# A change to a kernel

A Trainium2 kernel in Tile. Each change is traced through the code before it is run; then its result is given, and at the end why.

## The inputs

From the reference program:

~~~python
D_MODEL = 1024
BATCH = 1
SEQ = 512
DEPTH = 2
RET_HEADS = 8
RET_DK = 64
RET_DV = 128
RET_CHUNK = 128
RET_THETA = 10000.0
DSA_HEADS = 8
DSA_DIM = 64
ROT_DIM = DSA_DIM // 4
ROPE_THETA = 500000.0
IDX_HEADS = 4
IDX_DIM = 64
TOPK_MAX = 256
Q_BLOCK = 128
RWKV_HEADS = 8
RWKV_DIM = 64
DECAY_LORA = 64
AAA_LORA = 64
GATE_LORA = 128
RWKV_GN_EPS = 64e-5
D_FF = 2816
RMS_EPS = 1e-6
NEG_INF = -1e30
N_BRANCH = 3
RET_WIDTH = RET_HEADS * RET_DV
DSA_WIDTH = DSA_HEADS * DSA_DIM
RWKV_WIDTH = RWKV_HEADS * RWKV_DIM
RET_SIZES = (RET_HEADS * RET_DK, RET_HEADS * RET_DK, RET_HEADS * RET_DV, RET_HEADS * RET_DV)
DSA_SIZES = (DSA_HEADS * DSA_DIM, DSA_DIM, DSA_DIM, IDX_HEADS * IDX_DIM, IDX_DIM, IDX_HEADS)
RWKV_SIZES = (RWKV_WIDTH, RWKV_WIDTH, RWKV_WIDTH, DECAY_LORA, AAA_LORA, GATE_LORA)
GATE_COLS = N_BRANCH * D_MODEL
GROUP_SIZES = (sum(RET_SIZES), sum(DSA_SIZES), sum(RWKV_SIZES), GATE_COLS)
N_IN = sum(GROUP_SIZES)
_drawn_inputs = setup_inputs
def setup_inputs(seed: int = 0) -> dict:
    key = jax.random.key(seed)
    ks = iter(jax.random.split(key, 32))
    L, D = DEPTH, D_MODEL
    def normal(shape, scale):
        return jax.random.normal(next(ks), shape, jnp.float32) * scale
    def gain(shape):
        return 1.0 + normal(shape, 0.02)
    decay_base = jnp.tile(jnp.linspace(-6.0, 1.0, RWKV_DIM, dtype=jnp.float32), RWKV_HEADS)
    return {
        'x': normal((BATCH, SEQ, D), 1.0),
        'norm_ffa': gain((L, D)),
        'ffa_w_in': normal((L, D, 2 * D_FF), D ** -0.5),
        'ffa_w_out': normal((L, D_FF, D), D_FF ** -0.5),
        'norm_mix': gain((L, D)),
        'w_in': normal((L, D, N_IN), D ** -0.5),
        'rwkv_mu': jax.random.uniform(next(ks), (L, sum(RWKV_SIZES)), jnp.float32, 0.05, 0.95),
        'rwkv_w0': decay_base[None, :] + normal((L, RWKV_WIDTH), 0.1),
        'rwkv_w2': normal((L, DECAY_LORA, RWKV_WIDTH), 0.1 * DECAY_LORA ** -0.5),
        'rwkv_a0': normal((L, RWKV_WIDTH), 0.1),
        'rwkv_a2': normal((L, AAA_LORA, RWKV_WIDTH), 0.5 * AAA_LORA ** -0.5),
        'rwkv_g2': normal((L, GATE_LORA, RWKV_WIDTH), GATE_LORA ** -0.5),
        'rwkv_k_k': 0.85 + normal((L, RWKV_WIDTH), 0.02),
        'rwkv_k_a': 1.0 + normal((L, RWKV_WIDTH), 0.02),
        'rwkv_r_k': normal((L, RWKV_HEADS, RWKV_DIM), 0.1),
        'rwkv_ln_w': gain((L, RWKV_WIDTH)),
        'rwkv_ln_b': normal((L, RWKV_WIDTH), 0.02),
        'p_ret': normal((L, RET_WIDTH, D), RET_WIDTH ** -0.5),
        'p_dsa': normal((L, DSA_WIDTH, D), DSA_WIDTH ** -0.5),
        'p_rwkv': normal((L, RWKV_WIDTH, D), RWKV_WIDTH ** -0.5),
        'w_out': normal((L, D, D), D ** -0.5),
        'norm_ffb': gain((L, D)),
        'ffb_w_in': normal((L, D, 2 * D_FF), D ** -0.5),
        'ffb_w_out': normal((L, D_FF, D), D_FF ** -0.5),
        'norm_final': gain((D,)),
    }
def setup_inputs(seed=0):
    import zlib
    import numpy as np
    out = dict(_drawn_inputs(seed))
    spreads = {}
    factors = {'norm_ffa': 3.083,
     'rwkv_w2': 8.0,
     'rwkv_a0': 3.303,
     'rwkv_k_k': 23.832,
     'rwkv_k_a': 5.677,
     'rwkv_ln_w': 21.695,
     'rwkv_ln_b': 20.966,
     'norm_ffb': 4.545,
     'norm_final': 8.14}
    for name, (base, spread) in spreads.items():
        noise = np.random.default_rng([zlib.crc32(name.encode()), seed]).standard_normal(out[name].shape)
        drawn = base * np.exp(spread * noise) if base else spread * noise
        out[name] = __import__('jax').numpy.asarray(drawn.astype(out[name].dtype))
    for name, factor in factors.items():
        out[name] = (out[name] * factor).astype(out[name].dtype)
    return out
~~~

## The kernel

This version passes the check below. Parts that the changes do not touch are left out, as marked.

~~~python
from collections import deque
from contextlib import ExitStack, contextmanager
import concourse.bass as bass
import numpy as np
from concourse import mybir
P = 128
F32 = mybir.dt.float32
F32R = mybir.dt.float32r
I32 = mybir.dt.int32
BF16 = mybir.dt.bfloat16
AF = mybir.ActivationFunctionType
ALU = mybir.AluOpType
T = 512
D = 1024
KC = 8
DFF = 2816
NF = DFF // P
class Core:
    def __init__(self, tc, ctx):
        self.tc, self.nc, self.ctx = tc, tc.nc, ctx
        self.n = 0
        self.work, self.urgent, self.between = iter(()), deque(), True
        self.early = deque()
        self.level = {"rec": 0, "split": 200000, "norm": 400000, "late": 800000}
        pool = lambda n, **kw: ctx.enter_context(tc.tile_pool(name=n, bufs=1, **kw))
        self.psp = pool("psp", space=bass.MemoryType.PSUM)
        self.cp = pool("cp")
        self.wp = pool("wp")
        self.xp = pool("xp")
        self.dp = pool("dp", space=bass.MemoryType.DRAM)
    def nm(self, s):
        self.n += 1
        return f"{s}_{self.n}"
    def ps(self, tag="f"):
        return self.psp.tile([P, T], F32, tag=tag, name=self.nm("ps" + tag), bufs={"d": 4, "r": 2, "f": 2}[tag])
    def dram(self, sh, tag, bufs=1):
        return self.dp.tile(sh, F32, tag=tag, name=self.nm(tag), bufs=bufs)
    def split(self, x, hi, lo):
        self.nc.scalar.activation(hi, x, AF.Copy)
        self.nc.vector.tensor_tensor(out=lo, in0=x, in1=hi.bitcast(F32), op=ALU.subtract)
    def load(self, src, n):
        raw = self.wp.tile([P, T], F32, tag="raw", name=self.nm("raw"), bufs=4)
        self.nc.sync.dma_start(raw[:, :n], src)
        return raw
    def wslot(self, src, n):
        raw = self.early.popleft() if self.early else self.load(src, n)
        hi = self.wp.tile([P, T], F32R, tag="whi", name=self.nm("whi"), bufs=3)
        lo = self.wp.tile([P, T], F32R, tag="wlo", name=self.nm("wlo"), bufs=3)
        with self.at("split"):
            self.split(raw[:, :n], hi[:, :n], lo[:, :n])
        return hi, lo
    @contextmanager
    def at(self, level):
        s, self.tc.cur_priority = self.tc.cur_priority, self.level[level]
        yield
        self.level[level], self.tc.cur_priority = self.tc.cur_priority, s
    def fill(self, n=None, after=None):
        with ExitStack() as es:
            es.enter_context(self.at("norm"))
            if after:
                es.enter_context(self.tc.issue_after(after.ins))
            while n != 0 and (self.urgent or n):
                g = self.urgent[0] if self.urgent and self.between else self.work
                try:
                    new = next(g)
                except StopIteration:
                    if g is self.work:
                        break
                    self.urgent.popleft()
                    continue
                if g is self.work:
                    self.between = new
                if new == "wait":
                    break
                if n and not new:
                    n -= 1
    def turn(self, out, x):
        return self.nc.tensor.transpose(out, x, self.ident)
    def run(self, gen):
        while True:
            try:
                next(gen)
            except StopIteration as e:
                return e.value
    def mm3(self, out, a, b, start, stop):
        nc = self.nc
        (ah, al), (bh, bl) = a, b
        nc.tensor.matmul(out, ah, bh, start=start, stop=False)
        yield
        nc.tensor.matmul(out, ah, bl, start=False, stop=False)
        yield
        nc.tensor.matmul(out, al, bh, start=False, stop=stop)
        yield
    def dense(self, w, x):
        yield True
        pt = self.ps("d")
        n = len(x)
        for s0 in range(0, n, 4):
            nk = min(4, n - s0)
            hi, lo = self.wslot(w[:, s0:s0 + nk, :].rearrange("p k f -> p (k f)"), nk * P)
            for k in range(nk):
                f = slice(k * P, k * P + P)
                yield from self.mm3(pt, (hi[:, f], lo[:, f]), x[s0 + k], s0 + k == 0, s0 + k == n - 1)
        return pt
    def dense_tok(self, w, n, evac):
        yield True
        pts = [self.ps("d") for _ in range(4)]
        for k in range(KC):
            hi, lo = self.wslot(w[:, k, :], n)
            xh, xl = self.xg[k]
            for t in range(4):
                f = slice(t * P, t * P + P)
                yield from self.mm3(pts[t][:, :n], (xh[:, f], xl[:, f]), (hi[:, :n], lo[:, :n]), k == 0, k == KC - 1)
        for t in range(4):
            evac(t, pts[t][:, :n])
    def rsqrt(self, x, sh, p, tag):
        nc = self.nc
        y = p.tile(sh, F32, tag=tag + "y", name=self.nm(tag), bufs=1)
        t = p.tile(sh, F32, tag=tag + "t", name=self.nm(tag), bufs=1)
        nc.vector.tensor_scalar(out=y.bitcast(I32), in0=x.bitcast(I32), scalar1=-0.5, scalar2=float(0x5F3759DF),
                                op0=ALU.mult, op1=ALU.add)
        for _ in range(3):
            nc.vector.tensor_tensor(out=t, in0=y, in1=y, op=ALU.mult)
            nc.vector.scalar_tensor_tensor(out=t, in0=t, scalar=-0.5, in1=x, op0=ALU.mult, op1=ALU.mult)
            nc.vector.scalar_tensor_tensor(out=y, in0=t, scalar=1.5, in1=y, op0=ALU.add, op1=ALU.mult)
        return y
    def prep(self, x, c, gi, p):
        nc = self.nc
        g = self.gains[:, gi, c:c + 1]
        hi = self.xp.tile([P, T], F32R, tag=f"xh{c}", name=self.nm("xh"))
        lo = self.xp.tile([P, T], F32R, tag=f"xl{c}", name=self.nm("xl"))
        nc.scalar.activation(hi, x, AF.Copy, scale=g)
        nc.vector.scalar_tensor_tensor(out=lo, in0=x, scalar=g, in1=hi.bitcast(F32), op0=ALU.mult, op1=ALU.subtract)
        if c == 0:
            self.xg = []
        self.xg.append((hi, lo))
        self.square(x, c, p)
    def square(self, x, c, p):
        nc = self.nc
        sq = p.tile([P, T], F32, tag="sq", name=self.nm("sq"), bufs=2)
        nc.scalar.activation(sq, x, AF.Square)
        if 0 < c < KC - 1:
            nc.gpsimd.tensor_tensor(out=sq, in0=sq, in1=self.ssq[0], op=ALU.add)
        self.ssq = [self.ssq[0], sq] if c == KC - 1 else [sq]
    def rstd(self, p, keep=True):
        nc = self.nc
        pt = self.ps()
        for i, sq in enumerate(self.ssq):
            for t in range(4):
                nc.tensor.matmul(pt[:, 4 * i + t:4 * i + t + 1], sq[:, t * P:(t + 1) * P], self.ones[:, :1], start=True, stop=True)
        ms = p.tile([P, 4], F32, tag="ms", name=self.nm("ms"))
        nc.vector.tensor_scalar(out=ms, in0=pt[:, :4], scalar1=1.0 / D, scalar2=1e-6, op0=ALU.mult, op1=ALU.add)
        nc.vector.scalar_tensor_tensor(out=ms, in0=pt[:, 4:8], scalar=1.0 / D, in1=ms, op0=ALU.mult, op1=ALU.add)
        self.rs = self.rsqrt(ms, [P, 4], self.xp, "rs")
        pb = self.ps()
        for t in range(4):
            self.turn(pb[:, t * P:t * P + P], self.rs[:, t:t + 1].to_broadcast([P, P]))
        if not keep:
            return pb
        self.rb = self.xp.tile([P, T], F32, tag="rb", name=self.nm("rb"))
        nc.scalar.activation(self.rb, pb, AF.Copy)
    def ffn(self, xT, w_in, w_out, out_cb, done):
        nc, tc = self.nc, self.tc
        with tc.tile_pool(name=self.nm("ffn"), bufs=1, reuse_waits="tile") as fp:
            tl = lambda tag, bufs=1, dt=F32: fp.tile([P, T], dt, tag=tag, name=self.nm(tag), bufs=bufs)
            act = []
            for j in range(NF):
                pg, pu = self.run(self.dense(w_in[j], self.xg)), self.run(self.dense(w_in[NF + j], self.xg))
                g, u, s = tl("g", 2), tl("u", 2), tl("s", 2)
                nc.vector.tensor_tensor(out=g, in0=pg, in1=self.rb, op=ALU.mult)
                nc.scalar.activation(s, g, AF.Tanh, scale=0.5)
                nc.vector.scalar_tensor_tensor(out=s, in0=s, scalar=1.0, in1=g, op0=ALU.add, op1=ALU.mult)
                nc.vector.tensor_tensor(out=u, in0=pu, in1=self.rb, op=ALU.mult)
                nc.gpsimd.tensor_tensor(out=u, in0=s, in1=u, op=ALU.mult)
                hi, lo = tl(f"ah{j}", dt=F32R), tl(f"al{j}", dt=F32R)
                self.split(u, hi, lo)
                act.append((hi, lo))
            for o in range(KC):
                pt = self.run(self.dense(w_out[o], act))
                nc.vector.scalar_tensor_tensor(out=xT[o], in0=pt, scalar=0.25, in1=xT[o], op0=ALU.mult, op1=ALU.add)
                out_cb(o, fp)
            done(fp)
C0 = float(np.exp(np.float64(-0.5)))
MU, W0, A0, KK, KA, RK, LNW, LNB, NPAR = 0, 14, 18, 22, 26, 30, 34, 38, 42
FZ, FV, FD, FB, FE = 11, 38, 29, 5, 46
FP = 12, 11, 11, 15
FM = 6, 0, 2, 7
FC = 4, 4, 3, 5
FF = 0, 7, 15, 15
F0 = 56
class Rwkv:
    def __init__(self, K, pool, par, w2a2, g2, cst, y_out):
        self.K, self.nc, self.tc, self.p = K, K.nc, K.tc, pool
        self.cst, self.y_out = cst, y_out
        self.gate, self.done, self.late = None, False, False
        nc = self.nc
        self.par = self.t("par", [P, NPAR])
        nc.sync.dma_start(self.par, par)
        raw = self.t("tha")
        nc.sync.dma_start(raw, w2a2)
        self.wa = self.stack(raw)
        self.g2 = self.t("g2")
        nc.sync.dma_start(self.g2, g2)
        self.bones = self.t("bones", [P, P], dt=F32R)
        nc.vector.tensor_copy(self.bones, cst["bones"])
        self.omm = self.t("omm", [P, 14])
        nc.vector.tensor_scalar(out=self.omm, in0=self.par[:, MU:MU + 14], scalar1=-1.0, scalar2=1.0, op0=ALU.mult, op1=ALU.add)
        self.hwa = self.t("hwa", [P, 8])
        nc.vector.tensor_scalar(out=self.hwa, in0=self.par[:, W0:W0 + 8], scalar1=0.5, scalar2=None, op0=ALU.mult)
        self.hka = self.t("hka", [P, 4])
        nc.vector.tensor_scalar(out=self.hka, in0=self.par[:, KA:KA + 4], scalar1=0.5, scalar2=None, op0=ALU.mult)
        self.oka = self.t("oka", [P, 4])
        nc.vector.tensor_scalar(out=self.oka, in0=self.hka, scalar1=-1.0, scalar2=1.0, op0=ALU.mult, op1=ALU.add)
        self.nkk = self.t("nkkc", [P, 4])
        nc.vector.tensor_scalar(out=self.nkk, in0=self.par[:, KK:KK + 4], scalar1=-1.0, scalar2=None, op0=ALU.mult)
        self.mt, self.zo = self.t("mt", [P, 8, P]), self.t("zo", [P, 8, P])
        for h in range(2):
            s, o = slice(64 * h, 64 * h + 64), slice(64 - 64 * h, 128 - 64 * h)
            nc.gpsimd.memset(self.mt[s, :, o], 0.0)
            nc.gpsimd.memset(self.zo[s, :, s], 0.0)
    def t(self, tag, sh=(P, T), bufs=1, dt=F32):
        return self.p.tile(list(sh), dt, tag=tag, name=self.K.nm(tag), bufs=bufs)
    def stack(self, x):
        nc, r = self.nc, []
        for h in range(2):
            s, o = slice(64 * h, 64 * h + 64), slice(64 - 64 * h, 128 - 64 * h)
            y = self.t(f"stack{h}", dt=F32R)
            nc.scalar.activation(y[s], x[s], AF.Copy)
            nc.vector.tensor_tensor(out=y[o], in0=x[s], in1=y[s].bitcast(F32), op=ALU.subtract)
            r.append(y)
        return r
    def wide(self, h, ch):
        nc, s, z = self.nc, slice(64 * h, 64 * h + 64), self.K.ps("r")
        nc.tensor.matmul(z, self.wa[h][:, ch], self.lh[h], start=True, stop=False)
        self.mm = nc.tensor.matmul(z, self.wa[h][s, ch], self.ll[s], start=False, stop=True)
        return z
    def shift(self, b, ps, out):
        nc = self.nc
        with self.K.at("rec"):
            pt = self.t("P", [P, T + 1], bufs=2)
            nc.gpsimd.memset(pt[:, 0:1], 0.0)
            nc.vector.tensor_tensor(out=pt[:, 1:], in0=ps, in1=self.K.rb, op=ALU.mult)
            nc.scalar.activation(out, pt[:, 1:], AF.Copy, scale=self.omm[:, b:b + 1])
            nc.vector.scalar_tensor_tensor(out=out, in0=pt[:, :T], scalar=self.par[:, MU + b:MU + b + 1], in1=out,
                                           op0=ALU.mult, op1=ALU.add)
    def lora(self, blk):
        nc = self.nc
        la, self.sg = self.t("bc"), self.t("sg")
        self.lh, self.ll = [self.t(f"lh{h}", dt=F32R) for h in range(2)], self.t("ll", dt=F32R)
        self.shift(12, (yield from blk(12)), la)
        self.shift(13, (yield from blk(13)), self.sg)
        with self.K.at("rec"):
            nc.scalar.activation(la[0:64, :], la[0:64, :], AF.Tanh)
            for h in range(2):
                s = slice(64 * h, 64 * h + 64)
                for o in (slice(0, 64), slice(64, 128)):
                    nc.scalar.activation(self.lh[h][o], la[s], AF.Copy)
                nc.vector.tensor_tensor(out=self.ll[s], in0=la[s], in1=self.lh[h][s].bitcast(F32), op=ALU.subtract)
            nc.scalar.activation(self.sg, self.sg, AF.Tanh, scale=0.5)
            nc.gpsimd.tensor_scalar(out=self.sg, in0=self.sg, scalar1=0.5, scalar2=0.5, op0=ALU.mult, op1=ALU.add)
    def front(self, p, blk):
        r, k, v = (self.t(n) for n in "rkv")
        for b, x in ((4 + p, k), (p, r), (8 + p, v)):
            self.shift(b, (yield from blk(b)), x)
        self.rkv = r, k, v
    def pairs(self, blk):
        K = self.K
        K.run(self.lora(blk))
        K.run(self.front(0, blk))
        self.blk = blk
        K.fill(F0)
        nxt = self.next(0)
        for p in range(4):
            d = nxt
            K.fill(FM[p])
            with K.at("rec"):
                self.chain(d)
            K.fill()
            if p < 3:
                nxt = self.next(p + 1)
                self.late = p == 2
            with K.at("rec"):
                self.post(d)
        self.done = True
    def next(self, p):
        with self.K.at("rec"), ExitStack() as es:
            if self.gate:
                es.enter_context(self.tc.issue_after(self.gate.ins))
            d = self.front2(p, *self.rkv)
            self.mid(d)
            return d
    def front2(self, p, r, k, v):
        nc, K, c = self.nc, self.K, self.cst
        par = self.par
        col = lambda a, i=p: a[:, i:i + 1]
        v3 = lambda a: a.rearrange("p (c t) -> p c t", c=8)
        ch = slice(p * P, (p + 1) * P)
        zw = self.wide(0, ch)
        cum = self.t("cum", [P, 8, 65])
        nc.scalar.activation(cum[:, :, 0], zw[:, 0:8], AF.Copy, scale=0.0)
        nc.scalar.activation(cum[:, :, 1:], v3(zw), AF.Tanh, scale=0.5, bias=col(self.hwa))
        nc.gpsimd.tensor_scalar(out=cum[:, :, 1:], in0=cum[:, :, 1:], scalar1=0.5, scalar2=0.5, op0=ALU.mult, op1=ALU.add)
        cf = cum.rearrange("p c t -> p (c t)")
        nc.vector.tensor_tensor_scan(out=cf, data0=c["rmask"], data1=cf, initial=0.0, op0=ALU.mult, op1=ALU.add)
        E = self.t("E", [P, 8, 65])
        nc.vector.scalar_tensor_tensor(out=E, in0=cum[:, :, 64:65].to_broadcast([P, 8, 65]), scalar=-0.5, in1=cum,
                                       op0=ALU.mult, op1=ALU.add)
        Ei = self.t("cum", [P, 8, 65])
        nc.scalar.activation(Ei, E, AF.Exp, scale=C0)
        nc.scalar.activation(E, E, AF.Exp, scale=-C0)
        gch = self.t("gch", [P, 8])
        nc.vector.tensor_tensor(out=gch[:, 0:7], in0=E[:, 0:7, 64], in1=E[:, 1:8, 64], op=ALU.mult)
        za = self.wide(1, ch)
        K.fill(FF[p], self.mm)
        tha = self.t("tha")
        nc.scalar.activation(tha, za, AF.Tanh, scale=0.5, bias=col(self.hwa, 4 + p))
        kh = self.t("kh")
        nc.vector.tensor_scalar(out=kh, in0=tha, scalar1=col(self.hka), scalar2=col(self.oka), op0=ALU.mult, op1=ALU.add)
        nc.gpsimd.tensor_tensor(out=kh, in0=kh, in1=k, op=ALU.mult)
        sq = self.t("rsq")
        nc.scalar.activation(sq, k, AF.Square, scale=par[:, KK + p:KK + p + 1])
        pss = K.ps("r")
        for i in range(4):
            mm = nc.tensor.matmul(pss[:, 2 * i:2 * i + 2], sq[:, i * P:(i + 1) * P], c["ind2"], start=True, stop=True)
        K.fill(FF[p], mm)
        s8 = self.t("s8", [P, 8])
        nc.vector.tensor_scalar(out=s8, in0=pss[:, :8], scalar1=1e-24, scalar2=None, op0=ALU.max)
        inv = K.rsqrt(s8, [P, 8], self.p, "kkr")
        bc = self.t("bc", [P, 8, 64])
        nc.vector.tensor_copy(bc, inv[:, :, None].to_broadcast([P, 8, 64]))
        bcf = bc.rearrange("p (i h) d -> p i (h d)", h=2)
        psi = K.ps("r")
        for i in range(4):
            mm = K.turn(psi[:, i * P:(i + 1) * P], bcf[:, i, :])
        K.fill(FF[p], mm)
        kkn = self.t("bc")
        nc.vector.scalar_tensor_tensor(out=kkn, in0=k, scalar=col(self.nkk), in1=psi, op0=ALU.mult, op1=ALU.mult)
        bt = self.t("rsq")
        nc.vector.scalar_tensor_tensor(out=bt, in0=r, scalar=par[:, RK + p:RK + p + 1], in1=kh, op0=ALU.mult, op1=ALU.mult)
        psb = K.ps("r")
        bh, bl = (self.t("P", bufs=2, dt=F32R) for _ in range(2))
        nc.scalar.activation(bh, bt, AF.Copy)
        nc.gpsimd.tensor_tensor(out=bl, in0=bt, in1=bh.bitcast(F32), op=ALU.subtract)
        nc.tensor.matmul(psb, self.bones, bh, start=True, stop=False)
        mm = nc.tensor.matmul(psb, self.bones, bl, start=False, stop=True)
        K.fill(FF[p], mm)
        bv = self.t("bv", bufs=2)
        nc.vector.tensor_tensor(out=bv, in0=v, in1=psb, op=ALU.mult)
        nc.vector.scalar_tensor_tensor(out=tha, in0=tha, scalar=1.0, in1=kkn, op0=ALU.add, op1=ALU.mult)
        st = [self.t("stk0", [P, 8, P]), self.t("stk1", [P, 8, P])]
        bk = self.t("bk", [P, 8, P])
        for h in range(2):
            q = slice(64 * h, 64 * h + 64)
            o0, o1 = (slice(0, 64), slice(64, 128)) if h == 0 else (slice(64, 128), slice(0, 64))
            nc.vector.scalar_tensor_tensor(out=bk[q, :, o0], in0=v3(tha)[q], scalar=-0.5, in1=Ei[q, :, 1:], op0=ALU.mult, op1=ALU.mult)
            nc.gpsimd.tensor_tensor(out=bk[q, :, o1], in0=v3(kh)[q], in1=Ei[q, :, 1:], op=ALU.mult)
            nc.vector.tensor_tensor(out=st[h][q, :, o0], in0=v3(kkn)[q], in1=E[q, :, 0:64], op=ALU.mult)
            nc.gpsimd.tensor_tensor(out=st[h][q, :, o1], in0=v3(r)[q], in1=E[q, :, 1:65], op=ALU.mult)
        return dict(p=p, v=v, bv=bv, st=st, bk=bk, gch=gch)
    def mid(self, d):
        nc, K, c = self.nc, self.K, self.cst
        st, bk, v = d["st"], d["bk"], d["v"]
        zo, nb = self.zo, self.t("kh", [P, 8, 64])
        for q in range(2):
            for h in range(2):
                s = slice(64 * h, 64 * h + 64)
                o = slice(64 - 64 * h, 128 - 64 * h)
                z = K.ps("r")
                for i in range(4):
                    ck = 4 * q + i
                    zl = nc.tensor.matmul(z[:, i * P:(i + 1) * P], bk[s, ck, :], st[h][s, ck, :], start=True, stop=True)
                K.fill(FZ, zl)
                z3 = z.rearrange("p (i t) -> p i t", i=4)
                mk = c["zmask"][:, h, None, :].to_broadcast([P, 4, P])
                cs = slice(4 * q, 4 * q + 4)
                nc.vector.tensor_tensor(out=nb[s, cs, :], in0=z3[s, :, s], in1=mk[s, :, s], op=ALU.mult)
                nc.vector.tensor_tensor(out=zo[s, cs, o], in0=z3[s, :, o], in1=mk[s, :, o], op=ALU.mult)
                nc.vector.tensor_tensor(out=st[h][o, cs, :], in0=z3[o], in1=mk[o], op=ALU.mult)
        with self.tc.issue_after(zl.ins):
            bt = d["bt"] = self.t("bkt", [P, 8, P])
            for q in range(2):
                pt = K.ps("r")
                for i in range(4):
                    K.turn(pt[:, i * P:(i + 1) * P], bk[:, 4 * q + i, :])
                nc.scalar.activation(bt[:, 4 * q:4 * q + 4, :], pt.rearrange("p (c t) -> p c t", c=4), AF.Copy)
            sv = d["sv"] = [self.t("sv0", [P, 8, 64]), self.t("sv1", [P, 8, 64])]
            pv = K.ps("r")
            for i in range(4):
                self.gate = K.turn(pv[:, i * P:(i + 1) * P], v[:, i * P:(i + 1) * P])
            pv4 = pv.rearrange("p (i h d) -> p i h d", i=4, h=2)
            for h in range(2):
                o = slice(64 - 64 * h, 128 - 64 * h)
                for par in range(2):
                    src = pv4[64 * par:64 * par + 64, :, h, :]
                    nc.scalar.activation(sv[h].rearrange("p (i e) d -> p i e d", e=2)[o, :, par, :], src, AF.Copy)
                nc.gpsimd.memset(sv[h][64 * h:64 * h + 64, 0, :], 0.0)
        if d["p"] < 3:
            K.urgent.append(self.front(d["p"] + 1, self.blk))
        K.fill(FV, self.gate)
        dn = K.dram([4, 8, 32, 32], "dn", 2)
        N = self.t("N", [P, 32, 32])
        for h in range(2):
            for b in range(2):
                src = nb[64 * h + 32 * b:64 * h + 32 * b + 32, :, 32 * b:32 * b + 32]
                nc.sync.dma_start(dn[2 * h + b].rearrange("c s t -> s c t"), src)
        nc.sync.dma_start(N, dn.rearrange("b c s t -> (b c) s t")[None].to_broadcast([4, 32, 32, 32]))
        X = self.t("cum", [P, 8, 32])
        tmp = self.t("E", [P, 8 * 31])
        nc.sync.dma_start(X, c["idg"])
        FI, pz = FP[d["p"]], K.ps("r")
        for u in range(31):
            n, w = u // 4 + 1, 31 - u
            tv = tmp[:, :n * w].rearrange("p (s j) -> p s j", s=n)
            nc.gpsimd.tensor_tensor(out=tv, in0=X[:, 0:n, u:u + 1].to_broadcast([P, n, w]),
                                    in1=N[:, u:u + 1, u + 1:].to_broadcast([P, n, w]), op=ALU.mult)
            nc.gpsimd.tensor_tensor(out=X[:, 0:n, u + 1:], in0=X[:, 0:n, u + 1:], in1=tv, op=ALU.add)
            if FI and (u % 4 == 3 or u == 30):
                pace = nc.tensor.matmul(pz[:, u:u + 1], K.ident, X[:, 0, u + 1:u + 2], start=True, stop=True)
                K.fill(FI if u < 30 else FD, pace)
        dx = K.dram([4, 8, 32, 32], "dx", 2)
        nc.sync.dma_start(dx.rearrange("b c (i g) t -> g (b c) i t", g=4), X)
        mt = self.mt
        m1 = self.t("m1", [P, 8, 32])
        for h in range(2):
            a = 64 * h
            for b in range(2):
                nc.sync.dma_start(mt[a + 32 * b:a + 32 * b + 32, :, a + 32 * b:a + 32 * b + 32], dx[2 * h + b].rearrange("c s t -> s c t"))
            nc.vector.transpose(m1[a:a + 32].rearrange("p c t -> p (c t)"), mt[a:a + 32, :, a:a + 32])
            nc.gpsimd.memset(mt[a + 32:a + 64, :, a:a + 32], 0.0)
        pc = K.ps("r")
        cc = m1
        for a in (0, 64):
            for ck in range(8):
                mm = nc.tensor.matmul(pc[a + 32:a + 64, ck * 32:ck * 32 + 32], nb[a:a + 32, ck, 32:64], m1[a:a + 32, ck, :],
                                      start=True, stop=True)
        K.fill(2 * FB, mm)
        for a in (0, 64):
            nc.scalar.activation(cc[a + 32:a + 64], pc[a + 32:a + 64, :256].rearrange("p (c t) -> p c t", c=8), AF.Copy)
        for a in (0, 64):
            for ck in range(8):
                mm = nc.tensor.matmul(pc[a:a + 32, ck * 32:ck * 32 + 32], cc[a + 32:a + 64, ck, :], mt[a + 32:a + 64, ck, a + 32:a + 64],
                                      start=True, stop=True)
        K.fill(2 * FB, mm)
        for a in (0, 64):
            nc.scalar.activation(mt[a:a + 32, :, a + 32:a + 64], pc[a:a + 32, :256].rearrange("p (c t) -> p c t", c=8), AF.Copy)
    def chain(self, d):
        nc, K = self.nc, self.K
        st, bt, sv, gch = (d[x] for x in ("st", "bt", "sv", "gch"))
        Y = d["Y"] = self.t("Y", [P, 8, 64])
        half = lambda h: (slice(64 * h, 64 * h + 64), slice(64 - 64 * h, 128 - 64 * h))
        for ck in range(8):
            a = K.ps("r")
            a3 = a.rearrange("p (n h d) -> p n h d", n=4, h=2)
            for h in range(2):
                mm = nc.tensor.matmul(a3[:, 0, h, :], st[h][:, ck, :], sv[h][:, ck, :], start=True, stop=True)
            K.fill(FC[d["p"]], mm)
            X = self.t("cx", [P, P], bufs=2)
            nc.vector.tensor_copy(X, a[:, :P])
            uv = self.t("uv", [P, 2, 64], bufs=2)
            uvf = uv.rearrange("p h d -> p (h d)")
            for h in range(2):
                s, o = half(h)
                nc.gpsimd.tensor_copy(uv[o, h, :], sv[h][o, ck, :])
            mm = nc.tensor.matmul(a[:, 2 * P:3 * P], self.mt[:, ck, :], X, start=True, stop=True)
            K.fill(FC[d["p"]], mm)
            for h in range(2):
                s, o = half(h)
                nc.vector.tensor_copy(uv[s, h, :], a3[s, 2, h, :])
            if ck < 7:
                B = self.t("cb", [P, 64], bufs=2)
                for h in range(2):
                    s, o = half(h)
                    nc.vector.tensor_scalar(out=B[s], in0=sv[h][s, ck, :], scalar1=gch[s, ck:ck + 1], scalar2=None, op0=ALU.mult)
                nc.tensor.matmul(a[:, P:2 * P], bt[:, ck, :], uvf, start=True, stop=True)
                for h in range(2):
                    s, o = half(h)
                    nc.vector.scalar_tensor_tensor(out=sv[h][s, ck + 1, :], in0=a3[s, 1, h, :], scalar=gch[s, ck:ck + 1], in1=B[s],
                                                   op0=ALU.mult, op1=ALU.add)
            mm = nc.tensor.matmul(a[:, 3 * P:], self.zo[:, ck, :], uvf, start=True, stop=True)
            K.fill(FC[d["p"]] if ck < 7 else FE, mm)
            for h in range(2):
                s, o = half(h)
                nc.vector.tensor_tensor(out=Y[o, ck, :], in0=a3[o, 3, h, :], in1=X[o, s], op=ALU.add)
    def post(self, d):
        nc, K, p = self.nc, self.K, d["p"]
        Y, par = d["Y"], self.par
        m = self.t("gm", [P, 8])
        nc.vector.tensor_reduce(out=m, in_=Y, axis=mybir.AxisListType.X, op=ALU.add)
        nc.vector.tensor_scalar(out=m, in0=m, scalar1=-1.0 / 64, scalar2=None, op0=ALU.mult)
        nc.vector.tensor_tensor(out=Y, in0=Y, in1=m[:, :, None].to_broadcast([P, 8, 64]), op=ALU.add)
        q = self.t("rsq").rearrange("p (c d) -> p c d", c=8)
        nc.scalar.activation(q, Y, AF.Square)
        nc.vector.tensor_reduce(out=m, in_=q, axis=mybir.AxisListType.X, op=ALU.add)
        nc.vector.tensor_scalar(out=m, in0=m, scalar1=1.0 / 64, scalar2=64e-5, op0=ALU.mult, op1=ALU.add)
        rs = K.rsqrt(m, [P, 8], self.p, "gnr")
        nc.vector.tensor_tensor(out=Y, in0=Y, in1=rs[:, :, None].to_broadcast([P, 8, 64]), op=ALU.mult)
        y = self.t("bc")
        y3 = y.rearrange("p (c t) -> p c t", c=8)
        for q in range(2):
            pt = K.ps("r")
            for ck in range(4):
                last = K.turn(pt[0:64, ck * P:ck * P + P], Y[:, 4 * q + ck, :])
            for h in range(2):
                s = slice(64 * h, 64 * h + 64)
                src = pt.rearrange("p (c t) -> p c t", c=4)[0:64, :, 64 - 64 * h:128 - 64 * h]
                nc.vector.tensor_scalar(out=y3[s, 4 * q:4 * q + 4, :], in0=src, scalar1=par[s, LNW + p:LNW + p + 1],
                                        scalar2=par[s, LNB + p:LNB + p + 1], op0=ALU.mult, op1=ALU.add)
        nc.gpsimd.tensor_tensor(out=y, in0=y, in1=d["bv"], op=ALU.add)
        pg = K.ps("r")
        with self.tc.issue_after(last.ins):
            nc.tensor.matmul(pg, self.g2[:, p * P:(p + 1) * P], self.sg, start=True, stop=True)
        nc.vector.tensor_tensor(out=y, in0=y, in1=pg, op=ALU.mult)
        self.y_out(p, y)
RG = [1.0 - 2.0 ** (-5.0 - h) for h in range(8)]
class Ret:
    def __init__(self, K, pool, cst, y_out):
        self.K, self.nc, self.tc, self.p, self.c, self.y_out = K, K.nc, K.tc, pool, cst, y_out
        self.gate = None
        self.S = [self.t(f"S{h}", [P, 3, P]) for h in range(2)]
        for h in range(2):
            self.nc.gpsimd.memset(self.S[h][64 - 64 * h:128 - 64 * h], 0.0)
    def t(self, tag, sh=(P, T), bufs=1):
        return self.p.tile(list(sh), F32, tag=tag, name=self.K.nm(tag), bufs=bufs)
    def quarter(self, q, w):
        K, nc, c = self.K, self.nc, self.c
        X = [None] * 4
        kd = self.t("kd", [P, 4, P])
        self.dm, self.qdec = self.t("dm", [P, 2, P]), self.t("qdec", [P, P])
        nc.sync.dma_start(self.dm, c["dmask"][:, 2 * q:2 * q + 2, :])
        nc.sync.dma_start(self.qdec, c["qdec"][:, q, :])
        def evac(t, ps):
            x = X[t] = self.t("X", bufs=4)
            nc.scalar.activation(x, ps, AF.Copy, scale=K.rs[:, t:t + 1])
            x4 = x[:, 0:256].rearrange("p (h e d) -> p h e d", h=4, e=2)
            m = self.t("m", [P, 4, 2, 32])
# ... lines 536 to 542 left out
            nc.gpsimd.tensor_tensor(out=kd[:, t, :].rearrange("p (h d) -> p h d", h=2), in0=x3[:, 2:4, :],
                                    in1=c["kdec"][:, 2 * q:2 * q + 2, None].to_broadcast([P, 2, 64]), op=ALU.mult)
        yield from K.dense_tok(w, 512, evac)
        with ExitStack() as es:
            if self.gate:
# ... lines 548 to 550 left out
        K, nc, c = self.K, self.nc, self.c
# ... lines 552 to 610 left out
class Dsa:
    def __init__(self, K, pool, cst, y_out):
        self.K, self.nc, self.tc, self.p, self.c, self.y_out = K, K.nc, K.tc, pool, cst, y_out
    def t(self, tag, sh=(P, T), bufs=1, dt=F32):
        return self.p.tile(list(sh), dt, tag=tag, name=self.K.nm(tag), bufs=bufs)
    def parts(self, pt, h, tag):
        nc = self.nc
        hi, lo = self.t(tag + "h", dt=F32R), self.t(tag + "l", dt=F32R)
        s = slice(64 * h, 64 * h + 64)
        for o in (slice(0, 64), slice(64, 128)):
            nc.scalar.activation(hi[o], pt[s], AF.Copy)
        for o in (slice(0, 64), slice(64, 128)):
            nc.vector.tensor_tensor(out=lo[o], in0=pt[s], in1=hi[s].bitcast(F32), op=ALU.subtract)
        return hi, lo
    def halves(self, k, tag, bufs=1):
        hi, a = k
        b = self.t(tag, bufs=bufs, dt=F32R)
        self.nc.vector.tensor_copy(b[64:128], a[64:128])
        for x, s in ((b, slice(0, 64)), (a, slice(64, 128))):
            self.nc.gpsimd.tensor_copy(x[s], self.K.zero[s].to_broadcast([64, T]))
        return hi, (a, b)
    def stack(self, pt):
        nc = self.nc
        r = []
        for h in range(2):
            s, o = slice(64 * h, 64 * h + 64), slice(64 - 64 * h, 128 - 64 * h)
            x = self.t("qs", bufs=4, dt=F32R)[:, :pt.shape[1]]
            nc.scalar.activation(x[s], pt[s], AF.Copy)
            nc.vector.tensor_tensor(out=x[o], in0=pt[s], in1=x[s].bitcast(F32), op=ALU.subtract)
            r.append(x)
        return r
    def dot(self, out, q, k, h):
        n = out.shape[1]
        self.nc.tensor.matmul(out, q, k[0][:, :n], start=True, stop=False)
        return self.nc.tensor.matmul(out, q, k[1][h][:, :n], start=False, stop=True)
    def rope(self, x, nh, t):
        nc, c = self.nc, self.c
        m = self.t("rm", [P, 8, 16])
        for e in range(2):
            f, g = slice(8 * e, 8 * e + 8), slice(8 - 8 * e, 16 - 8 * e)
            nc.gpsimd.tensor_tensor(out=m[:, :nh, f], in0=x[:, :, g], in1=c["dss"][:, t:t + 1, f].to_broadcast([P, nh, 8]), op=ALU.mult)
        nc.gpsimd.tensor_tensor(out=x[:, :, 0:16], in0=x[:, :, 0:16], in1=c["dcc"][:, t:t + 1, :].to_broadcast([P, nh, 16]), op=ALU.mult)
        nc.gpsimd.tensor_tensor(out=x[:, :, 0:16], in0=x[:, :, 0:16], in1=m[:, :nh, :], op=ALU.add)
    def index(self, w):
        K, nc, c = self.K, self.nc, self.c
        X = [None] * 4
        self.v = self.t("v", [P, 4, P], dt=F32R)
        wh = self.t("wh", [P, 4, 4])
        def evac(t, ps):
            x = X[t] = self.t("X", bufs=6)
            nc.scalar.activation(x[:, :452], ps, AF.Copy, scale=K.rs[:, t:t + 1])
            self.rope(x[:, :384].rearrange("p (h d) -> p h d", h=6), 6, t)
            nc.gpsimd.tensor_copy(self.v[:, t, 0:64], x[:, 384:448])
            nc.gpsimd.tensor_tensor(out=self.v[:, t, 64:], in0=x[:, 384:448], in1=self.v[:, t, 0:64].bitcast(F32), op=ALU.subtract)
            nc.vector.tensor_scalar(out=wh[:, t, :], in0=x[:, 448:452], scalar1=0.0625, scalar2=None, op0=ALU.mult)
        yield from K.dense_tok(w, 452, evac)
        pt = K.ps()
        for t in range(4):
# ... lines 669 to 679 left out
        with K.at("late"):
            for qt in range(1, 4):
                nk = (qt + 1) * P
                sc, B = self.t("sc"), self.t(f"B{qt}", [P, nk], dt=BF16)
                for h in range(4):
# ... lines 685 to 689 left out
                    if h == 0:
                        nc.vector.tensor_scalar(out=sc[:, :nk], in0=r[:, :nk], scalar1=wc, scalar2=None, op0=ALU.mult)
                    else:
                        nc.vector.scalar_tensor_tensor(out=sc[:, :nk], in0=r[:, :nk], scalar=wc, in1=sc[:, :nk], op0=ALU.mult, op1=ALU.add)
                dgl = sc[:, qt * P:nk]
                nc.gpsimd.affine_select(out=dgl, in_=dgl, pattern=[[-1, P]], compare_op=ALU.is_ge, fill=-1e30, base=0,
                                        channel_multiplier=1)
                src = sc
# ... lines 698 to 704 left out
    def attend(self, w):
        K, nc = self.K, self.nc
        X = [None] * 4
# ... lines 708 to 710 left out
        def evac(t, ps):
            x = X[t] = self.t("X", bufs=6)
            nc.scalar.activation(x, ps, AF.Copy, scale=r8[:, t:t + 1])
            self.rope(x.rearrange("p (h d) -> p h d", h=8), 8, t)
        yield from K.dense_tok(w, 512, evac)
        last = self.last
        for qt in range(4):
# ... lines 718 to 723 left out
            for b in range(4):
                L = [self.t("L", bufs=2) for _ in range(2)]
# ... lines 726 to 756 left out
CONSTS = ("ident", "ind2", "bones", "zmask", "rmask", "rcc", "rss", "dcc", "dss", "kdec", "cdec", "tri")
NTH = 24
NWARM = 8
def gate(K, w, tl):
    ps = yield from K.dense(w, K.xg)
    g, th = tl("g", 2), tl("th", 2)
    K.nc.vector.tensor_tensor(out=g, in0=ps, in1=K.rb, op=ALU.mult)
    K.nc.scalar.activation(th, g, AF.Tanh, scale=0.5)
    return g, th
def gates(K, l, pool, a, yret, thd):
    nc = K.nc
    tl = lambda tag, bufs=1, dt=F32: pool.tile([P, T], dt, tag=tag, name=K.nm(tag), bufs=bufs)
    ys = []
    for b in range(8):
        x = tl("y")
        nc.sync.dma_start(x, yret[b])
        g, th = yield from gate(K, a["wf"][l, 14 + b], tl)
        nc.vector.scalar_tensor_tensor(out=g, in0=th, scalar=1.0, in1=g, op0=ALU.add, op1=ALU.mult)
        nc.vector.scalar_tensor_tensor(out=x, in0=g, scalar=0.5, in1=x, op0=ALU.mult, op1=ALU.mult)
        ys.append((tl(f"yh{b}", dt=F32R), tl(f"yl{b}", dt=F32R)))
        K.split(x, *ys[b])
    for j, d in enumerate(thd):
        _, th = yield from gate(K, a["wf"][l, 22 + j], tl)
        nc.sync.dma_start(d, th)
    return ys
MTAGS = ("r", T), ("k", T), ("v", T), ("tha", T), ("kh", T), ("cum", 520), ("E", 520), ("P", T + 1)
def merge(K, l, pool, mh, a, yr, yd, thd, rw):
    nc = K.nc
    tl = lambda tag, bufs=1, dt=F32: pool.tile([P, T], dt, tag=tag, name=K.nm(tag), bufs=bufs)
    while not rw.late:
        yield "wait"
    mg = [rw.t(tag, [P, n], 2 if tag == "P" else 1)[:, :T] for tag, n in MTAGS]
    for br, (nb, o, pw) in enumerate(((8, 0, "pret"), (4, 0, "pdsa"), (4, 4, "prw"))):
        while br == 2 and not rw.done:
            yield "wait"
        y = [] if br else yr
        for b in range(nb if br else 0):
            x = tl("y")
            nc.sync.dma_start(x, yd[br][b])
# ... lines 796 to 798 left out
        for j in range(KC):
            th, m = tl("th", 2), mg[j]
            nc.sync.dma_start(th, thd[8 * br + j])
            pp = yield from K.dense(a[pw][l, j], y)
            if br == 0:
                nc.vector.scalar_tensor_tensor(out=m, in0=th, scalar=1.0, in1=pp, op0=ALU.add, op1=ALU.mult)
            else:
                nc.vector.scalar_tensor_tensor(out=th, in0=th, scalar=1.0, in1=pp, op0=ALU.add, op1=ALU.mult)
                nc.gpsimd.tensor_tensor(out=m, in0=m, in1=th, op=ALU.add)
            if br == 2:
                K.split(m, *mh(j))
def mixer(K, l, a, c, xd, xnew, out_cb, done):
# ... lines 811 to 813 left out
    right = lambda n: tc.tile_pool(name=K.nm(n), bufs=1, side="right", reuse_waits="tile")
    def y_dsa(qt, b, y):
        nc.sync.dma_start(yd[1][b][:, qt * P:qt * P + P], y)
    blk = lambda b: K.dense(a["wf"][l, b], K.xg)
    rp = tc.alloc_tile_pool(name=K.nm("rw"), bufs=1, reuse_waits="tile")
    rw = Rwkv(K, rp, a["rpar"][l], a["w2a2"][l], a["g2"][l], dict(c, idg=a["idg"]), lambda p, y: nc.sync.dma_start(yd[2][p], y))
    box, mhl = {}, []
    def other():
        dp = tc.alloc_tile_pool(name=K.nm("dsa"), bufs=1, side="right", reuse_waits="tile")
        ds = Dsa(K, dp, c, y_dsa)
        with right("ret") as tp:
            rt = Ret(K, tp, dict(c, dmask=a["dmask"], qdec=a["qdec"]), lambda h, y: nc.sync.dma_start(yd[0][h], y))
            yield from ds.index(a["wd"][l])
            yield "index"
            for q in range(4):
                yield from rt.quarter(q, a["wt"][l, q])
        yield from ds.attend(a["wt"][l, 4])
        dp.release()
        box["x"] = xnew()
        box["p"] = tc.alloc_tile_pool(name=K.nm("mh"), bufs=1, side="right", reuse_waits="tile")
        mp = box["m"] = tc.alloc_tile_pool(name=K.nm("mrg"), bufs=1, reuse_waits="tile")
        ys = yield from gates(K, l, mp, a, yd[0], thd)
        yield from merge(K, l, mp, mh, a, ys, yd, thd, rw)
    def mh(j):
        lo = box["m"].tile([P, T], F32R, tag=f"y{'hl'[j // 4]}{j % 4}", name=K.nm("ml"), bufs=1)
        mhl.append((box["p"].tile([P, T], F32R, tag=f"mh{j}", name=K.nm("mh")), lo))
        return mhl[j]
    K.work = other()
    while next(K.work) != "index":
        pass
    rw.pairs(blk)
    K.run(K.work)
    x = box["x"]
    for o in range(KC):
        nc.sync.dma_start(x[o], xd[o])
    with tc.tile_pool(name=K.nm("nrm"), bufs=1, reuse_waits="tile") as np_:
        for o in range(KC):
            pt = K.run(K.dense(a["wo"][l, o], mhl))
            nc.vector.scalar_tensor_tensor(out=x[o], in0=pt, scalar=0.5, in1=x[o], op0=ALU.mult, op1=ALU.add)
            out_cb(o, np_)
# ... lines 854 to 857 left out
def hybrid(tc, a, out):
    nc = tc.nc
    with ExitStack() as ctx:
        K = Core(tc, ctx)
        tc.cur_priority = K.level["norm"]
        K.gains = K.cp.tile([P, 7, KC], F32, tag="gains", name="gains")
        nc.sync.dma_start(K.gains, a["gains"])
        K.ones = K.cp.tile([P, P], F32, tag="ones", name="ones")
        nc.vector.memset(K.ones, 1.0)
        K.zero = K.cp.tile([P, 1], F32, tag="zero", name="zero")
# ... lines 868 to 870 left out
        def xnew():
            box["p"] = tc.alloc_tile_pool(name=K.nm("x"), bufs=1, side="right", reuse_waits="tile")
            box["x"] = [box["p"].tile([P, T], F32, tag=f"x{o}", name=K.nm("x")) for o in range(KC)]
            return box["x"]
        x = xnew()
        c = {}
        def const(n):
            c[n] = K.cp.tile(list(a[n].shape), F32, tag=n, name=n)
            nc.sync.dma_start(c[n], a[n])
        with tc.tile_pool(name="in", bufs=1) as ip:
            warm, wps = ip.tile([P, P], F32, tag="warm", name="warm"), K.ps()
# ... lines 882 to 893 left out
        for l in range(2):
            def after_a(o, p):
                nc.sync.dma_start(xd[o], x[o])
                K.prep(x[o], o, 3 * l + 1, p)
# ... lines 898 to 904 left out
            if l == 0:
                K.ffn(x, a["ffb_in"][l], a["ffb_out"][l], lambda o, p: K.prep(x[o], o, 3, p), K.rstd)
            else:
                def fin(p):
                    rb = K.rstd(p, keep=False)
                    for o in range(KC):
                        nc.vector.scalar_tensor_tensor(out=x[o], in0=x[o], scalar=K.gains[:, 6, o:o + 1], in1=rb,
                                                       op0=ALU.mult, op1=ALU.mult)
                        nc.sync.dma_start(out[o * P:(o + 1) * P, :], x[o])
                K.ffn(x, a["ffb_in"][l], a["ffb_out"][l], lambda o, p: K.square(x[o], o, p), fin)
        box["p"].release()
def rope(seq, rot, theta):
    f=np.float32
    inv=(float(theta)**(-np.arange(0,rot,2)/rot)).astype(f)
    ang=np.arange(seq,dtype=f)[:,None]*inv[None,:]
    return np.cos(ang),np.sin(ang)
# ... lines 921 to 972 left out
def kernel(**inputs):
# ... lines 974 to 978 left out
    args = {n: nc.dram_tensor(f"in_{n}_dram", x.shape, mybir.dt.from_np(x.dtype), kind="ExternalInput").ap()
            for n, x in arrays.items()}
    out = nc.dram_tensor("out_0_dram", (D, T), F32, kind="ExternalOutput").ap()
# ... lines 982 to 986 left out
~~~

## The check

Each version is built for the chip and then run in the instruction-level simulator with its race detector on. The run must end, and the outputs must be finite and agree with the reference within bounds. A version can fail by a data race, a semaphore race, a deadlock, NaN or inf, wrong values, a read of memory that it has not written, or a refusal by the build. The simulator fills memory that was never written with NaN and refuses most reads of bytes that still belong to an earlier tile. Tile gives a tile its slot at its first write; tiles of one tag take their slots in the order in which the code first writes them, while other ready work may be reordered; a deadlock over slots is found when the kernel is built.

## Change 1, to the kernel above

~~~diff
--- before.py
+++ after.py
@@ -186,7 +186,7 @@
 FP = 12, 11, 11, 15
 FM = 6, 0, 2, 7
 FC = 4, 4, 3, 5
-FF = 0, 7, 15, 15
+FF = 0, 0, 0, 0
 F0 = 56
 class Rwkv:
     def __init__(self, K, pool, par, w2a2, g2, cst, y_out):
@@ -269,24 +269,25 @@
         K.run(self.front(0, blk))
         self.blk = blk
         K.fill(F0)
-        nxt = self.next(0)
+        nxt = self.next(self.front2(0, *self.rkv))
         for p in range(4):
             d = nxt
             K.fill(FM[p])
+            step = self.front2(p + 1, *self.rkv) if p < 3 else iter(())
             with K.at("rec"):
-                self.chain(d)
+                self.chain(d, step)
             K.fill()
             if p < 3:
-                nxt = self.next(p + 1)
+                nxt = self.next(step)
                 self.late = p == 2
             with K.at("rec"):
                 self.post(d)
         self.done = True
-    def next(self, p):
+    def next(self, step):
         with self.K.at("rec"), ExitStack() as es:
             if self.gate:
                 es.enter_context(self.tc.issue_after(self.gate.ins))
-            d = self.front2(p, *self.rkv)
+            d = self.K.run(step)
             self.mid(d)
             return d
     def front2(self, p, r, k, v):
@@ -308,8 +309,9 @@
         Ei = self.t("cum", [P, 8, 65])
         nc.scalar.activation(Ei, E, AF.Exp, scale=C0)
         nc.scalar.activation(E, E, AF.Exp, scale=-C0)
-        gch = self.t("gch", [P, 8])
+        gch = self.t("gch", [P, 8], 2)
         nc.vector.tensor_tensor(out=gch[:, 0:7], in0=E[:, 0:7, 64], in1=E[:, 1:8, 64], op=ALU.mult)
+        yield
         za = self.wide(1, ch)
         K.fill(FF[p], self.mm)
         tha = self.t("tha")
@@ -317,6 +319,7 @@
         kh = self.t("kh")
         nc.vector.tensor_scalar(out=kh, in0=tha, scalar1=col(self.hka), scalar2=col(self.oka), op0=ALU.mult, op1=ALU.add)
         nc.gpsimd.tensor_tensor(out=kh, in0=kh, in1=k, op=ALU.mult)
+        yield
         sq = self.t("rsq")
         nc.scalar.activation(sq, k, AF.Square, scale=par[:, KK + p:KK + p + 1])
         pss = K.ps("r")
@@ -329,6 +332,7 @@
         bc = self.t("bc", [P, 8, 64])
         nc.vector.tensor_copy(bc, inv[:, :, None].to_broadcast([P, 8, 64]))
         bcf = bc.rearrange("p (i h) d -> p i (h d)", h=2)
+        yield
         psi = K.ps("r")
         for i in range(4):
             mm = K.turn(psi[:, i * P:(i + 1) * P], bcf[:, i, :])
@@ -337,6 +341,7 @@
         nc.vector.scalar_tensor_tensor(out=kkn, in0=k, scalar=col(self.nkk), in1=psi, op0=ALU.mult, op1=ALU.mult)
         bt = self.t("rsq")
         nc.vector.scalar_tensor_tensor(out=bt, in0=r, scalar=par[:, RK + p:RK + p + 1], in1=kh, op0=ALU.mult, op1=ALU.mult)
+        yield
         psb = K.ps("r")
         bh, bl = (self.t("P", bufs=2, dt=F32R) for _ in range(2))
         nc.scalar.activation(bh, bt, AF.Copy)
@@ -347,6 +352,7 @@
         bv = self.t("bv", bufs=2)
         nc.vector.tensor_tensor(out=bv, in0=v, in1=psb, op=ALU.mult)
         nc.vector.scalar_tensor_tensor(out=tha, in0=tha, scalar=1.0, in1=kkn, op0=ALU.add, op1=ALU.mult)
+        yield
         st = [self.t("stk0", [P, 8, P]), self.t("stk1", [P, 8, P])]
         bk = self.t("bk", [P, 8, P])
         for h in range(2):
@@ -443,7 +449,7 @@
         K.fill(2 * FB, mm)
         for a in (0, 64):
             nc.scalar.activation(mt[a:a + 32, :, a + 32:a + 64], pc[a:a + 32, :256].rearrange("p (c t) -> p c t", c=8), AF.Copy)
-    def chain(self, d):
+    def chain(self, d, step):
         nc, K = self.nc, self.K
         st, bt, sv, gch = (d[x] for x in ("st", "bt", "sv", "gch"))
         Y = d["Y"] = self.t("Y", [P, 8, 64])
@@ -481,6 +487,8 @@
             for h in range(2):
                 s, o = half(h)
                 nc.vector.tensor_tensor(out=Y[o, ck, :], in0=a3[o, 3, h, :], in1=X[o, s], op=ALU.add)
+            if 1 <= ck <= 5:
+                next(step, None)
     def post(self, d):
         nc, K, p = self.nc, self.K, d["p"]
         Y, par = d["Y"], self.par
~~~

### Trace

**Step 1. Hunks in order.**
- `FF = 0, 0, 0, 0`: removes four fills of 7, 15 and 15 matmuls from `front2` for p = 1, 2, 3.
- `pairs`: creates `step = self.front2(p + 1, *self.rkv)` before `chain` and passes it in. `next` drains it with `K.run`.
- `gch` goes to two buffers of `[P, 8]`.
- `front2` gains five bare `yield`s. Its tags are cum, E, gch, tha, kh, rsq, s8, kkry, kkrt, bc, P, bv, stk0/1, bk and PSUM "r" (two buffers).
- `chain` calls `next(step, None)` after ck = 1..5.

**Step 2. Generator protocol.** Five `next` calls meet five yields, so after ck = 5 the step stands just before `st = [...]`. `K.run(step)` then writes st and bk, and `return dict(...)` arrives through `StopIteration.value`. `self.front2(0, *self.rkv)` runs whole in `next`. `step` for p = 3 is `iter(())`, and `next(step, None)` is harmless. Closed.

**Step 3. `gch` and other tiles that span the overlap.** `chain(p)` reads `gch[s, ck:ck + 1]` up to ck = 6, while the step writes the next gch at ck = 1. Two buffers cover this. bv has two, and `post(p)` reads the older one. st, bk and sv are written only after `chain(p)` is traced. The "cum", "E" and "kh" tiles of `mid(p)` (X, tmp, nb) have their last readers before `chain(p)`. These close.

**Step 4. PSUM "r" in the interleave.** Each step segment finishes its zw, za, pss, psi or psb inside one gap between two `a` tiles. Two slots suffice if the segment's inputs never wait on later chain work. That condition depends on r, k, v.

**Step 5. Which r, k, v does `step` get?** The arguments `*self.rkv` are evaluated when the generator is created, before `chain(p)`. `self.rkv = r, k, v` is set only at the end of `front(p + 1)`, which `mid(p)` puts in `K.urgent`. Formerly the unbounded `K.fill()` after `chain` drained urgent before `self.rkv` was read. Now only the fills after the append and through `K.fill(FM[p])` stand before the read.

`front` needs three `dense` calls of 8 × 3 = 24 counted yields, so 72, plus one further `next` to set `rkv`. The initial `yield True` of each dense is not counted. Urgent also waits until `self.between` is true, that is, until work ends its current dense_tok of 8 × 4 × 3 = 96 yields.

**Step 6. Budget between append and read.** It is FV 38 + 7 × FP (u = 3, 7, …, 27) + FD 29 (u = 30) + 2 × 10 + FM.
- p = 0: 38 + 84 + 29 + 20 + 6 = 177.
- p = 1: 38 + 77 + 29 + 20 + 0 = 164.
- p = 2: 38 + 77 + 29 + 20 + 2 = 166.

**Step 7. p = 0 by hand.** Parts of `quarter`, `heads` and `attend` are left out; the count takes them to yield nothing counted outside `dense_tok`. After "index", `K.fill(F0)` takes 56 of quarter 0. `FF[0]` is 0. Four fills of 11 give 100, so quarter 1 has 4 done and 92 left. Then `front(1)` is appended. Work takes 92, leaving 85 for urgent, which is at least 73. Front ends, `rkv` is new, and 177 − 92 − 72 = 13 go to quarter 2. The first step is right.

**Step 8. p = 1 by hand.** `chain(0)` fills 16 × 4 + 7 × 4 + 46 = 138. Work in quarter 2 goes to 13 + 138 = 151, so quarter 3 is at 55. In the old version the four `FF[1] = 7` fills would add 28 here; now they add 0. `mid(1)` adds 44, reaching 99: quarter 3 is done and attend's dense_tok has 3 done, 93 left. `front(2)` is appended. FV takes 38 and five fills of 11 take 55, exactly 93. The remainder is 22 + 29 + 20 + 0 = 71. Front needs 72 and a closing `next`. So `step = self.front2(2, *self.rkv)` receives the tiles of pair 1. With the old FF the remaining work would be 65 and the budget left 99, which shows what the removed fills paid for. Extra counted yields in attend would leave even less. Counted yields in the unseen heads could shift this alignment; that part stays open.

**Step 9. Consequence of the stale tuple.** By then `front(2)` has already traced the shifts into the new k and r. The first two fills of 4 in ck = 0 of `chain(1)` finish it, with the shift into the new v. Tags r, k and v have one buffer each. A tile's release depends on all its accessors, and `front2(2)` now adds later reads of the old r, k and v. So each new tile's first write must wait for those reads.

Does a cycle arise? Each `shift` takes `pt = self.t("P", [P, T + 1], bufs=2)`, and `out` reads it, so pt stays held while out has no slot. First writes on tag P go in order: pt(k2), pt(r2), pt(v2), bh, bl.
- pt(k2) is freed once old k has its last read, `kkn`. That can happen.
- pt(r2) waits for old r, last read in `st[h][q, :, o1]`. That write needs stk0/stk1, held until `chain(1)` ends.
- pt(v2) takes the slot freed by pt(k2), then waits for old v, read in `nc.vector.tensor_tensor(out=bv, in0=v, in1=psb, ...)`. That needs psb, which needs `bh`.
- `bh` needs a P slot, and both are held by pt(r2) and pt(v2).

bh waits for pt(v2), pt(v2) waits for bv, bv waits for psb, and psb waits for bh. For the other slot, `chain(1)`'s later `a` tiles follow psb on tag "r" in first-write order, so chain(1) cannot end and free stk0. The cycle closes on every schedule.

**Step 10. Other places.** If the tuple were current, no shift would be pending on P during the step, since `front(p + 2)` is appended only in `mid(p + 1)`. bh and bl would then get their slots, and the two-slot "r" use would proceed. `merge` takes r, k and v only after `self.late`, set after `next(3)`. New operands and engines are unchanged, so no refusal by the hardware rules is visible.

**Step 11. Weighing.** Buffer counts and yield counts hold. The weak point is reading `self.rkv` before the drain: the count gives 71 of 72 for p = 1. Stale tiles turn into a slot cycle on tag P, which the build would find before any wrong number is computed. Uncertainty remains over counted yields in the unseen heads. The forecast is a deadlock.

Verdict before the run: it deadlocks (chance of passing: 27 in 100).

### Result

The version deadlocked.

~~~text
DeadlockException: Deadlock detected!
Tile sv0_1730_7539 (needed by I-7548, InstMemset from kernel.py::402) is waiting for a slot of tag 'sv0' of pool 'rw_690' (bufs=1); all of that tag's slots are held by sv0_1276_5658.
Tile sv1_1731_7540 (needed by I-7551, InstMemset from kernel.py::402) is waiting for a slot of tag 'sv1' of pool 'rw_690' (bufs=1); all of that tag's slots are held by sv1_1277_5659.
Tile stk0_1695_7388 (needed by I-7394, InstTensorTensor from kernel.py::364) is waiting for a slot of tag 'stk0' of pool 'rw_690' (bufs=1); all of that tag's slots are held by stk0_1216_5389.
Tile stk1_1696_7389 (needed by I-7398, InstTensorTensor from kernel.py::364) is waiting for a slot of tag 'stk1' of pool 'rw_690' (bufs=1); all of that tag's slots are held by stk1_1217_5390.
Tile P_1649_7204 (needed by I-7206, InstActivation from kernel.py::347) is waiting for a slot of tag 'P' of pool 'rw_690' (bufs=2); all of that tag's slots are held by P_1555_6757, P_1576_6892.
Tile r_1537_6659 (needed by I-6760, InstActivation from kernel.py::243) is waiting for a slot of tag 'r' of pool 'rw_690' (bufs=1); all of that tag's slots are held by r_1052_4592.
Tile v_1539_6661 (needed by I-6895, InstActivation from kernel.py::243) is waiting for a slot of tag 'v' of pool 'rw_690' (bufs=1); all of that tag's slots are held by v_1054_4594.
Tile raw_1706_7425 (needed by I-7426, InstDMACopy from kernel.py::43) is waiting for a slot of tag 'raw' of pool 'wp' (bufs=4); all of that tag's slots are held by raw_1677_7308, raw_1680_7326, raw_1689_7357, raw_1692_7375.
Tile y_1657_7227 (needed by I-7228, InstDMACopy from kernel.py::780) is waiting for a slot of tag 'y' of pool 'mrg_1535' (bufs=1); all of that tag's slots are held by y_1630_7119.
Tile whi_1681_7328 (needed by I-7330, InstActivation from kernel.py::39) is waiting for a slot of tag 'whi' of pool 'wp' (bufs=3); all of that tag's slots are held by whi_1660_7232, whi_1667_7270, whi_1678_7310.
[cut]
~~~

## Trying a fix

Steps 5, 8 and 9 found this. P_1555_6757 and P_1576_6892 are the pt tiles feeding r_1537_6659 and v_1539_6661, which await r_1052_4592 and v_1054_4594; P_1649_7204 is bh. `self.rkv` must be current when `step` is created, so urgent work must drain first.

~~~diff
--- before.py
+++ after.py
@@ -274,4 +274,5 @@
             d = nxt
             K.fill(FM[p])
+            K.fill()
             step = self.front2(p + 1, *self.rkv) if p < 3 else iter(())
             with K.at("rec"):
~~~

The unbounded fill empties `K.urgent`, so the step reads the new r, k and v, and no shift is pending on tag P when bh asks for its slot. The old tiles have their last reads before the new ones are written. The interleave with the two PSUM slots of tag "r" is untested so far, and left-out parts could hold an early "wait". By the printed counts work stays well short of `merge`, so a pass is expected. Chance of passing: 88 in 100.

The patched version passed the check.

The run confirms that draining before the tuple is read removes the deadlock; the patched version was not run on a chip. The patch cures the fault and keeps the whole change. By the printed counts one filler matmul of `chain(1)`, the 72nd of front(2), is now placed before the chain. The old `K.fill()` after `chain` then finds nothing urgent and could go, which was not run. That work stays well short of `merge` holds for the added fills that have urgent work to drain; by the same counts work enters `merge` during `chain(3)`, when nothing is urgent and `self.late` is already set.

## Why change 1 failed

A generator's arguments are bound when it is created, by Python's rule, and a tile's slot is freed only after its last access, by Tile's. With one buffer, as on tags r, k and v, reads added to old tiles after their successors' writes are queued therefore delay those writes. Before the change, the unbounded `K.fill()` after `chain` ran before the tuple was read, so whatever a bounded fill left of `front` did no harm.

On a chip. The build stops while the instructions are being ordered, so no program exists and nothing reaches a chip.

The trace in hindsight. The forecast was right. Steps 5, 8 and 9 decided it: the early tuple, the count of 71 against 72, and the ring over tag P.

One slip, in step 9: "The first two fills of 4 in ck = 0 of `chain(1)` finish it". The first fill alone does: one yield makes 72, the next call runs the last shift and returns, and three go to work.

Steps 7 and 8 assumed no counted yields in left-out lines. The names `mrg_1535`, `r_1537_6659` and `v_1539_6661` support this: the front began directly as attend ended and the merge pool was opened. The message does not show the PSUM tag, so the stop of the chain over tag "r" stays likely. The patched version bears out step 10: with a current tuple the interleave passes.

To carry over. When a call is turned into a generator created earlier, check when its arguments are bound: if a queued producer still sets them, count the fills up to that line, and see whether old tiles gain readers after the new tiles' writes.
